# A change to a kernel

A Trainium2 kernel in Tile. Each change is traced through the code before it is run; then its result is given, and at the end why.

## The inputs

From the reference program:

~~~python
D_MODEL = 1024
BATCH = 1
SEQ = 512
DEPTH = 2
CONV_WIDTH = 31
RET_HEADS = 4
RET_QK_DIM = D_MODEL
RET_V_DIM = 2 * D_MODEL
RET_HEAD_QK = RET_QK_DIM // RET_HEADS
RET_HEAD_V = RET_V_DIM // RET_HEADS
RET_CHUNK = 128
ROPE_BASE = 10000.0
FFN_DIM = 2816
FFN_CONV_WIDTH = 3
N_MIXERS = 2
N_CONV_LAYERS = (DEPTH + 1) // 2
N_RET_LAYERS = DEPTH // 2
EPS = 1e-6
kernel_name = "hybrid_conformer_conv_retnet_convffn"
_drawn_inputs = setup_inputs
def setup_inputs(seed: int = 0) -> dict:
    key = jax.random.key(seed)
    ks = jax.random.split(key, 20)
    D, F = D_MODEL, FFN_DIM
    na, nb = N_CONV_LAYERS, N_RET_LAYERS
    def nrm(k, shape, scale):
        return jax.random.normal(k, shape, dtype=jnp.float32) * scale
    ret_in = 2 * RET_QK_DIM + 2 * RET_V_DIM
    return {
        "x": nrm(ks[0], (BATCH, SEQ, D), 1.0),
        "positions": jnp.broadcast_to(jnp.arange(SEQ, dtype=jnp.int32)[None, :], (BATCH, SEQ)),
        "conv_w_in": nrm(ks[1], (na, D, 2 * D), D ** -0.5),
        "conv_dw_w": nrm(ks[2], (na, CONV_WIDTH, D), CONV_WIDTH ** -0.5),
        "conv_dw_b": nrm(ks[3], (na, D), 0.01),
        "conv_ln_g": 1.0 + nrm(ks[4], (na, D), 0.01),
        "conv_ln_b": nrm(ks[5], (na, D), 0.01),
        "conv_w_out": nrm(ks[6], (na, D, D), D ** -0.5),
        "ret_w_in": nrm(ks[7], (nb, D, ret_in), D ** -0.5),
        "ret_gn_g": 1.0 + nrm(ks[8], (nb, RET_V_DIM), 0.01),
        "ret_w_out": nrm(ks[9], (nb, RET_V_DIM, D), RET_V_DIM ** -0.5),
        "ffn_w_in": nrm(ks[10], (DEPTH, D, 2 * F), D ** -0.5),
        "ffn_dw_w": nrm(ks[11], (DEPTH, FFN_CONV_WIDTH, F), FFN_CONV_WIDTH ** -0.5),
        "ffn_dw_b": nrm(ks[12], (DEPTH, F), 0.01),
        "ffn_w_out": nrm(ks[13], (DEPTH, F, D), F ** -0.5),
        "norm_mix_g": 1.0 + nrm(ks[14], (DEPTH, D), 0.01),
        "norm_ffn_g": 1.0 + nrm(ks[15], (DEPTH, D), 0.01),
        "final_g": 1.0 + nrm(ks[16], (D,), 0.01),
    }
def setup_inputs(seed=0):
    import zlib
    import numpy as np
    out = dict(_drawn_inputs(seed))
    spreads = {}
    factors = {'conv_dw_b': 3.586,
     'conv_ln_g': 6.156,
     'conv_ln_b': 6.655,
     'ret_gn_g': 8.0,
     'ffn_dw_b': 7.971,
     'norm_mix_g': 4.522,
     'norm_ffn_g': 5.243,
     'final_g': 5.711}
    for name, (base, spread) in spreads.items():
        noise = np.random.default_rng([zlib.crc32(name.encode()), seed]).standard_normal(out[name].shape)
        drawn = base * np.exp(spread * noise) if base else spread * noise
        out[name] = __import__('jax').numpy.asarray(drawn.astype(out[name].dtype))
    for name, factor in factors.items():
        out[name] = (out[name] * factor).astype(out[name].dtype)
    return out
~~~

## The kernel

This version passes the check below. Lines that stand in the diff are not repeated here, as marked.

~~~python
from contextlib import ExitStack
import numpy as np
import concourse.bass as bass
import concourse.tile as tile
from concourse import mybir
from concourse._compat import with_exitstack
F32 = mybir.dt.float32
F32R = mybir.dt.float32r
I32 = mybir.dt.int32
AF = mybir.ActivationFunctionType
ALU = mybir.AluOpType
PSUM = bass.MemoryType.PSUM
P = 128
D = 1024
S = 512
KD = D // P
NTB = S // P
CW = 31
H = 4
DK = 256
DV = 512
F = 2816
# ... lines 23 to 30 stand in the diff
    v = 0x28BE60DB9391054A7F09D5F47D4D377036D8A5664F10E4107F9458EAF7AEF158
    parts, shift = [], 256
    for i in range(4):
        w = (v >> (shift - 18 - 16 * i)) & (0x3FFFF if i == 0 else 0xFFFF)
        parts.append(float(w) * 2.0 ** (-18 - 16 * i))
    return parts
@with_exitstack
def trunk(ctx, tc, x, positions, conv_w_in, conv_dw_w, conv_dw_b, conv_ln_g, conv_ln_b, conv_w_out,
          ret_w_in, ret_gn_g, ret_w_out, ffn_w_in, ffn_dw_w, ffn_dw_b, ffn_w_out,
          norm_mix_g, norm_ffn_g, final_g, ident_d, decay_d, invf_d, out):
    nc = tc.nc
    pe, act, dve, pool = nc.tensor, nc.scalar, nc.vector, nc.gpsimd
    cp = ctx.enter_context(tc.tile_pool(name="cp", bufs=1))
    wp = ctx.enter_context(tc.tile_pool(name="wp", bufs=1))
    xp = ctx.enter_context(tc.tile_pool(name="xp", bufs=1))
    sp = ctx.enter_context(tc.tile_pool(name="sp", bufs=4))
    pp = ctx.enter_context(tc.tile_pool(name="pp", bufs=8, space=PSUM))
    def psum(name):
        return pp.tile([P, S], F32, tag="ps", name=name)
    descs = []
    def cols(w, r0, nk, c0, ncol):
        descs.append((w[r0:r0 + nk * P, c0:c0 + ncol].rearrange("(k p) c -> p k c", p=P), nk, ncol))
    for c in range(4):
        cols(conv_w_in[0], 0, 8, 256 * c, 256)
        cols(conv_w_in[0], 0, 8, D + 256 * c, 256)
    for g in range(2):
        for kc in range(2):
            cols(conv_w_out[0], 512 * kc, 4, 512 * g, 512)
    def ffn_descs(l):
        for f0, f1 in HALVES:
            for f in range(f0, f1, 2):
                cols(ffn_w_in[l], 0, 8, f * P, 256)
                cols(ffn_w_in[l], 0, 8, F + f * P, 256)
            for g in range(2):
                for f in range(f0, f1, 4):
                    cols(ffn_w_out[l], f * P, min(4, f1 - f), 512 * g, 512)
    ffn_descs(0)
    def qk_descs(h):
        for part in range(2):
            cols(ret_w_in[0], 0, 8, D * part + DK * h, DK)
    def vg_descs(h, part):
        for kc in range(2):
            cols(ret_w_in[0], 512 * kc, 4, 2 * D + 2 * D * part + DV * h, DV)
    def ro_descs(h):
        for g in range(2):
            cols(ret_w_out[0], DV * h, 4, 512 * g, 512)
# ... lines 77 to 85 stand in the diff
    ffn_descs(1)
    state = {"emitted": 0, "used": 0}
    ready = {}
    def emit_weights(i):
        src, nk, ncol = descs[i]
        n = nk * ncol
        raw = wp.tile([P, 2048], F32, tag="wr", bufs=3, name=f"wr{i}")
        rv = raw[:, :n].rearrange("p (k c) -> p k c", k=nk)
        nc.sync.dma_start(rv, src)
        per = 1024 // ncol
        his, los = [], []
        for s in range(0, n, 1024):
            hi = wp.tile([P, 1024], F32R, tag="wh", bufs=4, name=f"wh{i}_{s}")
            lo = wp.tile([P, 1024], F32R, tag="wl", bufs=4, name=f"wl{i}_{s}")
            act.copy(hi, raw[:, s:s + 1024])
            dve.tensor_tensor(out=lo, in0=raw[:, s:s + 1024], in1=hi.bitcast(F32), op=ALU.subtract)
            his.append(hi)
            los.append(lo)
        def at(k, c0, c1):
# ... lines 105 to 115 stand in the diff
        pe.matmul(ps, wh, xh, start=first, stop=False)
        pe.matmul(ps, wl, xh, start=False, stop=False)
        pe.matmul(ps, wh, xl, start=False, stop=last)
    ident = cp.tile([P, P], F32, name="ident")
    act.dma_start(ident, ident_d)
    ones = cp.tile([P, P], F32, name="ones")
    pool.memset(ones, 1.0)
    def row_params(name, srcs):
        n = sum(s.shape[0] for s in srcs)
        dst = cp.tile([P, n], F32, name=name)
        r = sp.tile([P, P], F32, tag="rows", bufs=2, name=name + "r")
        o = 0
        for s in srcs:
            act.dma_start(r[o:o + s.shape[0], :], s)
            o += s.shape[0]
        ps = psum(name + "p")
        pe.transpose(ps[:, :n], r[:n, :], ident[:n, :n])
        act.copy(dst, ps[:, :n])
        return dst
    def rows(ap):
        return ap.rearrange("(r p) -> r p", p=P)
    gains = row_params("gains", [rows(norm_mix_g[0]), rows(norm_mix_g[1]), rows(norm_ffn_g[0]), rows(norm_ffn_g[1]),
                                 rows(conv_dw_b[0]), rows(conv_ln_g[0]), rows(conv_ln_b[0])])
    mix_g = [gains[:, 0:8], gains[:, 8:16]]
    ffn_g = [gains[:, 16:24], gains[:, 24:32]]
    dwb, lng, lnb = gains[:, 32:40], gains[:, 40:48], gains[:, 48:56]
    xT = [cp.tile([P, S], F32, name=f"xT{k}") for k in range(KD)]
    def rsqrt_small(v, n, name):
        t = sp.tile([P, 8], I32, tag="rq_i", name=name + "i")[:, :n]
        y = sp.tile([P, 8], F32, tag="rq_y", name=name + "y")[:, :n]
# ... lines 146 to 171 stand in the diff
        if gain is None:
            act.copy(hi, src)
            dve.tensor_tensor(out=lo, in0=src, in1=hi.bitcast(F32), op=ALU.subtract)
        else:
# ... lines 176 to 255 stand in the diff
        mean = cv.tile([P, S], F32, tag="mean", bufs=1, name="mean")
        act.activation(mean, pmean, AF.Copy, scale=1.0 / D)
# ... lines 258 to 313 stand in the diff
            act.activation(t, t, AF.Silu)
            pool.tensor_tensor(out=t, in0=t, in1=norm.rb, op=ALU.mult)
# ... lines 316 to 321 stand in the diff
    def rotary_tables(rp):
        posi = rp.tile([P, S], I32, tag="r0", name="posi")
        act.dma_start(posi, positions.partition_broadcast(P))
        invf = cp.tile([P, 1], F32, name="invf")
        act.dma_start(invf, invf_d)
        ang = rp.tile([P, S], F32, tag="r1", name="ang")
        pool.tensor_copy(ang, posi)
        pool.tensor_scalar(out=ang, in0=ang, scalar1=invf, scalar2=None, op0=ALU.mult)
        c = [rp.tile([P, S], F32, tag=f"rc{j}", name=f"rc{j}") for j in range(3)]
        dve.tensor_scalar(out=c[0].bitcast(I32), in0=ang.bitcast(I32), scalar1=-65536, scalar2=None, op0=ALU.bitwise_and)
        pool.tensor_tensor(out=ang, in0=ang, in1=c[0], op=ALU.subtract)
        dve.tensor_scalar(out=c[1].bitcast(I32), in0=ang.bitcast(I32), scalar1=-65536, scalar2=None, op0=ALU.bitwise_and)
        pool.tensor_tensor(out=c[2], in0=ang, in1=c[1], op=ALU.subtract)
        q = inv_two_pi_parts()
# ... lines 336 to 384 stand in the diff
                    dve.tensor_tensor(out=a, in0=ps[c], in1=cos, op=ALU.mult)
                    dve.tensor_tensor(out=b, in0=ps[1 - c], in1=sin, op=ALU.mult)
                    pool.tensor_tensor(out=a, in0=a, in1=b, op=ALU.add if c else ALU.subtract)
                    qk.append(split(a, f"qk{h}{part}{c}", ("qkh", "qkl"), rt6))
            return qk
        def ret_vg(h, part):
            res = []
            if part:
                gn = rt.tile([P, DV], F32, tag="gn", bufs=1, name=f"gn{h}")
                act.dma_start(gn, ret_gn_g[:, DV * h:DV * (h + 1)].partition_broadcast(P))
            ps = [psum(f"vg{h}{part}{tb}") for tb in range(NTB)]
            for kc in range(2):
                w = weights()
                for tb in range(NTB):
                    for k in range(4):
                        kk = 4 * kc + k
                        xh, xl = n2.xs[kk]
                        mm3(ps[tb], xh[:, tb * P:(tb + 1) * P], xl[:, tb * P:(tb + 1) * P], *w(k, 0, 512),
                            kk == 0, kk == KD - 1)
            for tb in range(NTB):
                rc = n2.r[:, tb:tb + 1]
                if part == 0:
                    res.append(split(ps[tb], f"v{h}{tb}", ("vh", "vl"), rt6, rc))
                else:
                    g = rt.tile([P, DV], F32, tag="gg", bufs=4, name=f"gg{h}{tb}")
                    act.activation(g, ps[tb], AF.Silu, scale=rc)
                    pool.tensor_tensor(out=g, in0=g, in1=gn, op=ALU.mult)
                    res.append(g)
            return res
        def ret_scores(h, qk):
            (q0, q1, k0, k1) = qk
            dm = rt.tile([P, S], F32, tag="dm", bufs=1, name=f"dm{h}")
            act.dma_start(dm, decay_d[h])
            sc = []
            for j in range(NTB):
                n = S - j * P
                ps = psum(f"sc{h}{j}")
                for d, (q, kk) in enumerate(((q0, k0), (q1, k1))):
                    sl = slice(j * P, (j + 1) * P)
                    mm3(ps[:, :n], kk[0][:, sl], kk[1][:, sl], q[0][:, j * P:], q[1][:, j * P:], d == 0, d == 1)
                t = rt.tile([P, S], F32, tag="sct", bufs=2, name=f"sct{h}{j}")
                dve.tensor_tensor(out=t[:, :n], in0=ps[:, :n], in1=dm[:, :n], op=ALU.mult)
                hi = rt.tile([P, n], F32R, tag=f"sch{j}", bufs=1, name=f"sch{h}{j}")
                lo = rt.tile([P, n], F32R, tag=f"scl{j}", bufs=1, name=f"scl{h}{j}")
                act.copy(hi, t[:, :n])
                dve.tensor_tensor(out=lo, in0=t[:, :n], in1=hi.bitcast(F32), op=ALU.subtract)
                sc.append((hi, lo))
            return sc
        def ret_o(h, sc, v, gg):
            mv = sp.tile([P, NTB, 2], F32, tag="mv", bufs=2, name=f"mv{h}")
            pso = []
            for i in range(NTB):
                ps = psum(f"o{h}{i}")
                for j in range(i + 1):
                    sl = slice((i - j) * P, (i - j + 1) * P)
                    mm3(ps, sc[j][0][:, sl], sc[j][1][:, sl], *v[j], j == 0, j == i)
                st = sp.tile([P, 6], F32, tag="bst", bufs=2, name=f"bst{h}{i}")
                dve.bn_stats(st, ps)
                dve.bn_aggr(mv[:, i, :], st)
                pso.append(ps)
            var = sp.tile([P, NTB], F32, tag="gvar", bufs=2, name=f"gvar{h}")
            dve.tensor_scalar(out=var, in0=mv[:, :, 1], scalar1=EPS, scalar2=None, op0=ALU.add)
            r = rsqrt_small(var, NTB, f"gr{h}")
            nb = sp.tile([P, NTB], F32, tag="gnb", bufs=2, name=f"gnb{h}")
            dve.scalar_tensor_tensor(out=nb, in0=mv[:, :, 0], scalar=-1.0, in1=r, op0=ALU.mult, op1=ALU.mult)
            for i in range(NTB):
                t = rt.tile([P, DV], F32, tag="sct", bufs=2, name=f"on{h}{i}")
                act.activation(t, pso[i], AF.Identity, scale=r[:, i:i + 1], bias=nb[:, i:i + 1])
                pool.tensor_tensor(out=gg[i], in0=gg[i], in1=t, op=ALU.mult)
        def ret_t(h, gg):
            ys = []
            for e in range(4):
                ps = psum(f"yt{h}{e}")
                for i in range(NTB):
                    pe.transpose(ps[:, i * P:(i + 1) * P], gg[i][:, e * P:(e + 1) * P], ident)
                ys.append(split(ps, f"yt{h}{e}", ("yth", "ytl"), rt4))
            return ys
        rt6 = es.enter_context(tc.tile_pool(name="rt6", reuse_waits="tile", bufs=4))
        rt4 = es.enter_context(tc.tile_pool(name="rt4", reuse_waits="tile", bufs=4))
        qk = ret_qk(0)
# ... lines 465 to 480 stand in the diff
        xt = [lp.tile([P, D], F32, name=f"xt{tb}") for tb in range(NTB)]
        fgb = lp.tile([P, D], F32, name="fgb")
# ... lines 483 to 489 stand in the diff
                        ps = psum(f"xo{tb}{kh}")
                        for k in range(4):
                            pe.transpose(ps[:, k * P:(k + 1) * P], xT[4 * kh + k][:, tb * P:(tb + 1) * P], ident)
                        act.copy(xt[tb][:, kh * 512:(kh + 1) * 512], ps)
            nk = len(ys)
            for g in range(2):
                ps = [psum(f"lo{n}{g}{tb}") for tb in range(NTB)]
                for k0 in range(0, nk, 4):
                    w = weights()
                    kn = min(4, nk - k0)
                    for tb in range(NTB):
                        for k in range(kn):
                            yh, yl = ys[k0 + k]
                            mm3(ps[tb], yh[:, tb * P:(tb + 1) * P], yl[:, tb * P:(tb + 1) * P], *w(k, 0, 512),
                                k0 + k == 0, k0 + k == nk - 1)
                for tb in range(NTB):
                    d = xt[tb][:, g * 512:(g + 1) * 512]
                    dve.tensor_tensor(out=d, in0=ps[tb], in1=d, op=ALU.add)
                    if n == 1 and g == 1:
                        for q in range(2):
                            j = xp.tile([P, S], F32, tag="nsq", bufs=2, name=f"junk{tb}{q}")
                            act.activation(j, xt[tb][:, q * 512:(q + 1) * 512], AF.Square, accum_out=ssq[:, tb, q:q + 1])
                        vv = sp.tile([P, 1], F32, tag="fv", name=f"fv{tb}")
                        dve.tensor_tensor(out=vv, in0=ssq[:, tb, 0:1], in1=ssq[:, tb, 1:2], op=ALU.add)
                        dve.tensor_scalar(out=vv, in0=vv, scalar1=1.0 / D, scalar2=EPS, op0=ALU.mult, op1=ALU.add)
                        r = rsqrt_small(vv, 1, f"fr{tb}")
                        dve.scalar_tensor_tensor(out=xt[tb], in0=xt[tb], scalar=r, in1=fgb, op0=ALU.mult, op1=ALU.mult)
                        nc.sync.dma_start(out[0, tb * P:(tb + 1) * P, :], xt[tb])
    assert state["used"] == len(descs)
_INS = ['x', 'positions', 'conv_w_in', 'conv_dw_w', 'conv_dw_b', 'conv_ln_g', 'conv_ln_b', 'conv_w_out',
        'ret_w_in', 'ret_gn_g', 'ret_w_out', 'ffn_w_in', 'ffn_dw_w', 'ffn_dw_b', 'ffn_w_out',
        'norm_mix_g', 'norm_ffn_g', 'final_g']
def _constants():
    ident = np.eye(P, dtype=np.float32)
    gamma = 1.0 - np.exp2(-5.0 - np.arange(H, dtype=np.float64))
    dist = np.arange(S)[None, :] - np.arange(P)[:, None]
    decay = np.where(dist[None] >= 0, gamma[:, None, None] ** np.maximum(dist, 0)[None], 0.0) * DK ** -0.5
    e = np.arange(0, DK, 2, dtype=np.float32) / np.float32(DK)
    invf = np.float32(1.0) / np.power(np.float64(10000.0), e.astype(np.float64)).astype(np.float32)
    return {"ident": ident, "decay": decay.astype(np.float32), "invf": invf.astype(np.float32).reshape(P, 1)}
def kernel(**inputs):
    import concourse.bacc as _bacc
    from concourse.bass_utils import run_bass_kernel_spmd as _run
    nc = _bacc.Bacc("TRN2", target_bir_lowering=False, num_devices=1)
    arrays, args = {}, []
    def give(name, a):
        a = np.ascontiguousarray(a)
        arrays[f"in_{name}_dram"] = a
        args.append(nc.dram_tensor(f"in_{name}_dram", a.shape, mybir.dt.from_np(a.dtype), kind="ExternalInput").ap())
    for name in _INS:
        give(name, inputs[name])
    for name, a in _constants().items():
        give(name, a)
    args.append(nc.dram_tensor("out_0_dram", (1, S, D), F32, kind="ExternalOutput").ap())
    with tile.TileContext(nc, schedule_with_timeline_sim=True) as tc:
        trunk(tc, *args)
    r = _run(nc, [arrays], core_ids=[0])
    return r.results[0]["out_0_dram"]
~~~

## The check

Each version is built for the chip and then run in the instruction-level simulator with its race detector on. The run must end, and the outputs must be finite and agree with the reference within bounds. A version can fail by a data race, a semaphore race, a deadlock, NaN or inf, wrong values, a read of memory that it has not written, or a refusal by the build. The simulator fills memory that was never written with NaN and refuses most reads of bytes that still belong to an earlier tile. Tile gives a tile its slot at its first write; tiles of one tag take their slots in the order in which the code first writes them, while other ready work may be reordered; a deadlock over slots is found when the kernel is built. The race detector takes semaphore waits and drains, with what follows from them, as order. Queue order serves between TensorE's matmuls and transposes, except in the row-tile case below; on another engine it does not order a compute instruction's write after an earlier compute instruction's read, whatever the distance. It also counts as data races, when nothing orders them, two engines on one PSUM bank and 32-partition quadrant, reads included; two matmuls from different row tiles of one tiling mode into one bank and quadrant; and two Pool instructions in which different Q7 cores both read or both write the same 16 partitions, the cores being counted from each operand's start partition. A wait on an engine's compute instruction covers its earlier compute instructions. Most reads of SBUF or PSUM bytes last written under another tensor's name are refused, padding included.

## Change 1, to the kernel above

~~~diff
--- before.py
+++ after.py
@@ -23,8 +23,8 @@
 NF = F // P
 EPS = 1e-6
 HALVES = [(0, 12), (12, 22)]
-N_PE = 4
-N_PL = 7
+N_PE = [0, 4, 4, 4, 4, 4, 8, 10]
+N_PL = [11, 11, 11, 11, 11, 11, 10, 8]
 MAGIC = 12582912.0
 TWO_PI = float(np.float32(6.283185))
 def inv_two_pi_parts():
@@ -77,9 +77,9 @@
     qk_descs(0)
     for h in range(H):
         vg_descs(h, 0)
+        vg_descs(h, 1)
         if h:
             ro_descs(h - 1)
-        vg_descs(h, 1)
         if h + 1 < H:
             qk_descs(h + 1)
     ro_descs(H - 1)
@@ -105,11 +105,13 @@
             o = (k % per) * ncol
             return his[k // per][:, o + c0:o + c1], los[k // per][:, o + c0:o + c1]
         ready[i] = at
+    def weights_ahead(n):
+        while state["emitted"] < min(state["used"] + n, len(descs)):
+            emit_weights(state["emitted"])
+            state["emitted"] += 1
     def weights(ahead=1):
         i = state["used"]
-        while state["emitted"] < min(i + 1 + ahead, len(descs)):
-            emit_weights(state["emitted"])
-            state["emitted"] += 1
+        weights_ahead(1 + ahead)
         state["used"] += 1
         return ready.pop(i)
     def mm3(ps, wh, wl, xh, xl, first, last):
@@ -146,26 +148,32 @@
         c = sp.tile([P, 8], F32, tag="rq_c", name=name + "c")[:, :n]
         dve.tensor_scalar(out=t, in0=v.bitcast(I32), scalar1=1, scalar2=None, op0=ALU.logical_shift_right)
         dve.tensor_scalar(out=y.bitcast(I32), in0=t, scalar1=-1.0, scalar2=float(0x5F3759DF), op0=ALU.mult, op1=ALU.add)
-        for _ in range(4):
+        for _ in range(3):
             dve.scalar_tensor_tensor(out=c, in0=y, scalar=-0.5, in1=y, op0=ALU.mult, op1=ALU.mult)
             dve.tensor_tensor(out=c, in0=c, in1=v, op=ALU.mult)
             dve.scalar_tensor_tensor(out=y, in0=c, scalar=1.5, in1=y, op0=ALU.add, op1=ALU.mult)
         return y
-    def rstd_from(acc, scale, name, bufs=2):
-        ps = psum(name + "s")
-        for tb in range(NTB):
-            pe.matmul(ps[:, tb:tb + 1], acc[:, tb * P:(tb + 1) * P], ones[:, 0:1], start=True, stop=True)
-        v = sp.tile([P, NTB], F32, tag="rs_v", name=name + "v")
-        dve.tensor_scalar(out=v, in0=ps[:, :NTB], scalar1=scale, scalar2=EPS, op0=ALU.mult, op1=ALU.add)
-        r = rsqrt_small(v, NTB, name)
-        pb = psum(name + "b")
-        for tb in range(NTB):
-            dg = sp.tile([P, P], F32, tag="diag", name=f"{name}d{tb}")
-            dve.tensor_scalar(out=dg, in0=ident, scalar1=r[:, tb:tb + 1], scalar2=None, op0=ALU.mult)
-            pe.matmul(pb[:, tb * P:(tb + 1) * P], ones, dg, start=True, stop=True)
-        rb = xp.tile([P, S], F32, tag="rbc", bufs=bufs, name=name + "r")
-        act.copy(rb, pb)
-        return r, rb
+    class Rstd:
+        def __init__(self, name):
+            self.name = name
+        def stats(self, acc):
+            name = self.name
+            ps = psum(name + "s")
+            for tb in range(NTB):
+                pe.transpose(ps[:, tb * P:(tb + 1) * P], acc[:, tb * P:(tb + 1) * P], ident)
+            v = sp.tile([P, NTB], F32, tag="rs_v", name=name + "v")
+            dve.tensor_reduce(out=v, in_=ps.rearrange("p (t f) -> p t f", f=P), axis=mybir.AxisListType.X, op=ALU.add)
+            dve.tensor_scalar(out=v, in0=v, scalar1=1.0 / D, scalar2=EPS, op0=ALU.mult, op1=ALU.add)
+            self.r = rsqrt_small(v, NTB, name)
+        def bcast(self):
+            name = self.name
+            dg = xp.tile([P, NTB, P], F32, tag="nsq", bufs=2, name=name + "d")
+            dve.tensor_tensor(out=dg, in0=ident[:, None, :].to_broadcast([P, NTB, P]),
+                              in1=self.r[:, :, None].to_broadcast([P, NTB, P]), op=ALU.mult)
+            pb = psum(name + "b")
+            pe.matmul(pb, ones, dg.rearrange("p t f -> p (t f)"), start=True, stop=True)
+            self.rb = xp.tile([P, S], F32, tag="rbc", bufs=2, name=name + "r")
+            act.copy(self.rb, pb)
     def split(src, name, tags, hp, gain=None):
         hi = hp.tile([P, S], F32R, tag=tags[0], name=name + "h")
         lo = hp.tile([P, S], F32R, tag=tags[1], name=name + "l")
@@ -176,80 +184,134 @@
             act.activation(hi, src, AF.Copy, scale=gain)
             dve.scalar_tensor_tensor(out=lo, in0=src, scalar=gain, in1=hi.bitcast(F32), op0=ALU.mult, op1=ALU.subtract)
         return hi, lo
-    class Norm:
+    class Norm(Rstd):
         def __init__(self, gain, name):
-            self.gain, self.name, self.xs = gain, name, []
+            super().__init__(name)
+            self.gain, self.xs = gain, []
             self.acc = xp.tile([P, S], F32, tag="nacc", bufs=1, name=name + "acc")
         def add(self, k):
             self.xs.append(split(xT[k], f"{self.name}x{k}", ("xh", "xl"), xp8, self.gain[:, k:k + 1]))
-            if k == 0:
-                act.activation(self.acc, xT[k], AF.Square)
-            else:
-                sq = xp.tile([P, S], F32, tag="nsq", bufs=2, name=f"{self.name}sq{k}")
-                act.activation(sq, xT[k], AF.Square)
-                pool.tensor_tensor(out=self.acc, in0=self.acc, in1=sq, op=ALU.add)
-        def finish(self):
-            self.r, self.rb = rstd_from(self.acc, 1.0 / D, self.name)
-            return self
+            square_into(self.acc, xT[k], k, self.name)
+        def stats(self):
+            super().stats(self.acc)
+    def square_into(acc, src, k, name):
+        if k == 0:
+            act.activation(acc, src, AF.Square)
+        else:
+            sq = xp.tile([P, S], F32, tag="nsq", bufs=2, name=f"{name}sq{k}")
+            act.activation(sq, src, AF.Square)
+            (pool if k < KD - 1 else dve).tensor_tensor(out=acc, in0=acc, in1=sq, op=ALU.add)
     xp8 = ctx.enter_context(tc.tile_pool(name="xp8", bufs=8))
+    def proj_out(ins, name, norm):
+        nk = len(ins)
+        for g in range(2):
+            ps = [psum(f"{name}{g}_{c}") for c in range(4)]
+            for k0 in range(0, nk, 4):
+                w = weights()
+                kn = min(4, nk - k0)
+                for c in range(4):
+                    for k in range(kn):
+                        mm3(ps[c], *w(k, c * P, (c + 1) * P), *ins[k0 + k],
+                            k0 + k == 0, k0 + k == nk - 1)
+            for c in range(4):
+                m = 4 * g + c
+                dve.tensor_tensor(out=xT[m], in0=ps[c], in1=xT[m], op=ALU.add)
+                if norm is not None:
+                    norm.add(m)
+    PAD = CW - 1
     with ExitStack() as es:
         cv = es.enter_context(tc.tile_pool(name="cv", reuse_waits="tile", bufs=2))
-        xin = []
+        xin, xps = [], [psum(f"xn{k}") for k in range(KD)]
         for tb in range(NTB):
             t = cv.tile([P, D], F32, tag="xin", bufs=4, name=f"xin{tb}")
             nc.sync.dma_start(t, x[0, tb * P:(tb + 1) * P, :])
             xin.append(t)
-        n0 = Norm(mix_g[0], "n0")
-        for k in range(KD):
-            ps = psum(f"xt{k}")
-            for tb in range(NTB):
-                pe.transpose(ps[:, tb * P:(tb + 1) * P], xin[tb][:, k * P:(k + 1) * P], ident)
-            (act.copy if k % 2 else dve.tensor_copy)(xT[k], ps)
-            n0.add(k)
-        n0.finish()
+        weights_ahead(2)
+        ss0 = sp.tile([P, NTB, 2], F32, tag="ss0", bufs=1, name="ss0")
+        v0 = sp.tile([P, NTB], F32, tag="v0", bufs=1, name="v0")
+        for tb in range(NTB):
+            t = xin[tb]
+            xn = cv.tile([P, D], F32, tag="xnn", bufs=2, name=f"xnn{tb}")
+            act.activation(xn[:, :512], t[:, :512], AF.Square, accum_out=ss0[:, tb, 0:1])
+            dve.tensor_tensor(out=xn[:, 512:], in0=t[:, 512:], in1=t[:, 512:], op=ALU.mult)
+            dve.tensor_reduce(out=ss0[:, tb, 1:2], in_=xn[:, 512:], axis=mybir.AxisListType.X, op=ALU.add)
+            v = v0[:, tb:tb + 1]
+            dve.tensor_tensor(out=v, in0=ss0[:, tb, 0:1], in1=ss0[:, tb, 1:2], op=ALU.add)
+            dve.tensor_scalar(out=v, in0=v, scalar1=1.0 / D, scalar2=EPS, op0=ALU.mult, op1=ALU.add)
+            r = rsqrt_small(v, 1, f"n0{tb}")
+            dve.tensor_scalar(out=xn, in0=t, scalar1=r, scalar2=None, op0=ALU.mult)
+            for k in range(KD):
+                pe.transpose(xps[k][:, tb * P:(tb + 1) * P], xn[:, k * P:(k + 1) * P], ident)
+        x0 = [split(xps[k], f"n0x{k}", ("xh", "xl"), xp8, mix_g[0][:, k:k + 1]) for k in range(KD)]
         dwr = conv_dw_w[0].rearrange("t (k p) -> (t k) p", p=P)
         dw = [row_params("dwA", [dwr[0:124]]), row_params("dwB", [dwr[124:248]])]
         def tap(t, k):
             r = t * KD + k
             return dw[r // 124][:, r % 124:r % 124 + 1]
-        PAD = CW - 1
-        cs = []
-        pmean = None
-        for i in range(KD):
-            if i % 2 == 0:
-                wa = weights(ahead=2)
-                wg = weights(ahead=2)
-            sl = slice((i % 2) * P, (i % 2) * P + P)
-            pg, pa = psum(f"cg{i}"), psum(f"ca{i}")
-            for ps, w in ((pg, wg), (pa, wa)):
-                for k in range(KD):
-                    mm3(ps, *w(k, sl.start, sl.stop), *n0.xs[k], k == 0, k == KD - 1)
+        cs, hps, pls, paccs = {}, {}, {}, {}
+        def conv_mm(i, which):
+            ps = psum(f"c{which}{i}")
+            w = wts[which]
+            o = (i % 2) * P
+            for k in range(KD):
+                mm3(ps, *w(k, o, o + P), *x0[k], k == 0, k == KD - 1)
+            return ps
+        def conv_glu(i, pg, pa):
             g = cv.tile([P, S], F32, tag="cgr", name=f"cgr{i}")
-            dve.tensor_tensor(out=g, in0=pg, in1=n0.rb, op=ALU.mult)
-            act.activation(g, g, AF.Sigmoid)
-            pool.tensor_tensor(out=g, in0=g, in1=n0.rb, op=ALU.mult)
-            hp = cv.tile([P, PAD + S], F32, tag="hp", name=f"hp{i}")
+            act.activation(g, pg, AF.Sigmoid)
+            hp = cv.tile([P, PAD + S], F32, tag="hp", bufs=4, name=f"hp{i}")
             pool.memset(hp[:, :PAD], 0.0)
             dve.tensor_tensor(out=hp[:, PAD:], in0=pa, in1=g, op=ALU.mult)
-            pacc = psum(f"cacc{i}")
-            t = 0
-            for t in range(N_PE):
-                dg = cv.tile([P, P], F32, tag="dwd", bufs=4, name=f"dwd{i}_{t}")
-                act.activation(dg, ident, AF.Copy, scale=tap(t, i))
-                pe.matmul(pacc, dg, hp[:, t:t + S], start=t == 0, stop=t == N_PE - 1)
-            pl = cv.tile([P, S], F32, tag="pla", name=f"pla{i}")
-            for n, t in enumerate(range(N_PE, N_PE + N_PL)):
+            hps[i] = hp
+        def conv_pool_taps(i):
+            hp = hps[i]
+            pl = cv.tile([P, S], F32, tag="pla", bufs=2, name=f"pla{i}")
+            pls[i] = pl
+            for n in range(N_PL[i]):
+                t = N_PE[i] + n
                 if n == 0:
                     act.activation(pl, hp[:, t:t + S], AF.Identity, scale=tap(t, i), bias=dwb[:, i:i + 1])
                 else:
                     tm = cv.tile([P, S], F32, tag="plt", bufs=3, name=f"plt{i}_{t}")
                     act.activation(tm, hp[:, t:t + S], AF.Copy, scale=tap(t, i))
                     pool.tensor_tensor(out=pl, in0=pl, in1=tm, op=ALU.add)
-            for t in range(N_PE + N_PL, CW):
-                dve.scalar_tensor_tensor(out=pacc, in0=hp[:, t:t + S], scalar=tap(t, i), in1=pacc, op0=ALU.mult, op1=ALU.add)
+        def conv_pe_taps(i):
+            hp = hps[i]
+            paccs[i] = psum(f"cacc{i}")
+            for t in range(N_PE[i]):
+                dg = cv.tile([P, P], F32, tag="dwd", bufs=4, name=f"dwd{i}_{t}")
+                act.activation(dg, ident, AF.Copy, scale=tap(t, i))
+                pe.matmul(paccs[i], dg, hp[:, t:t + S], start=t == 0, stop=t == N_PE[i] - 1)
+        def conv_dve_taps(i):
+            hp, pacc = hps[i], paccs[i]
+            for t in range(N_PE[i] + N_PL[i], CW):
+                if t == 0:
+                    dve.tensor_scalar(out=pacc, in0=hp[:, t:t + S], scalar1=tap(t, i), scalar2=None, op0=ALU.mult)
+                else:
+                    dve.scalar_tensor_tensor(out=pacc, in0=hp[:, t:t + S], scalar=tap(t, i), in1=pacc, op0=ALU.mult, op1=ALU.add)
             c = cv.tile([P, S], F32, tag="cs", bufs=8, name=f"cs{i}")
-            dve.tensor_tensor(out=c, in0=pacc, in1=pl, op=ALU.add)
-            cs.append(c)
+            dve.tensor_tensor(out=c, in0=pacc, in1=pls[i], op=ALU.add)
+            cs[i] = c
+        wts = {}
+        for i in range(KD):
+            if i % 2 == 0:
+                wts["a"] = weights(ahead=2)
+                wts["g"] = weights(ahead=2)
+            pg = conv_mm(i, "g")
+            if i:
+                conv_pe_taps(i - 1)
+            pa = conv_mm(i, "a")
+            conv_glu(i, pg, pa)
+            if i:
+                conv_dve_taps(i - 1)
+            conv_pool_taps(i)
+        conv_pe_taps(KD - 1)
+        conv_dve_taps(KD - 1)
+        for k in range(KD):
+            ps = psum(f"xt{k}")
+            for tb in range(NTB):
+                pe.transpose(ps[:, tb * P:(tb + 1) * P], xin[tb][:, k * P:(k + 1) * P], ident)
+            act.copy(xT[k], ps)
         pmean = psum("cmean")
         for i in range(KD):
             pe.matmul(pmean, ones, cs[i], start=i == 0, stop=i == KD - 1)
@@ -258,56 +320,43 @@
         acc = xp.tile([P, S], F32, tag="nacc", bufs=1, name="lnacc")
         for i in range(KD):
             (pool if i % 4 == 3 else dve).tensor_tensor(out=cs[i], in0=cs[i], in1=mean, op=ALU.subtract)
-            if i == 0:
-                act.activation(acc, cs[i], AF.Square)
-            else:
-                sq = xp.tile([P, S], F32, tag="nsq", bufs=2, name=f"lnsq{i}")
-                act.activation(sq, cs[i], AF.Square)
-                pool.tensor_tensor(out=acc, in0=acc, in1=sq, op=ALU.add)
-        _, rb = rstd_from(acc, 1.0 / D, "ln")
+            square_into(acc, cs[i], i, "ln")
+        ln = Rstd("ln")
+        ln.stats(acc)
+        ln.bcast()
         zs = []
         for i in range(KD):
-            (pool if i % 4 == 3 else dve).tensor_tensor(out=cs[i], in0=cs[i], in1=rb, op=ALU.mult)
+            (pool if i % 4 == 3 else dve).tensor_tensor(out=cs[i], in0=cs[i], in1=ln.rb, op=ALU.mult)
             act.activation(cs[i], cs[i], AF.Silu, scale=lng[:, i:i + 1], bias=lnb[:, i:i + 1])
             zs.append(split(cs[i], f"z{i}", ("xh", "xl"), xp8))
-        def proj_out(ins, name, norm):
-            nk = len(ins)
-            for g in range(2):
-                ps = [psum(f"{name}{g}_{c}") for c in range(4)]
-                for k0 in range(0, nk, 4):
-                    w = weights()
-                    kn = min(4, nk - k0)
-                    for c in range(4):
-                        for k in range(kn):
-                            mm3(ps[c], *w(k, c * P, (c + 1) * P), *ins[k0 + k],
-                                k0 + k == 0, k0 + k == nk - 1)
-                for c in range(4):
-                    m = 4 * g + c
-                    dve.tensor_tensor(out=xT[m], in0=ps[c], in1=xT[m], op=ALU.add)
-                    if norm is not None:
-                        norm.add(m)
         n1 = Norm(ffn_g[0], "n1")
         proj_out(zs, "co", n1)
-        n1.finish()
     fr = [ffn_dw_w[l].rearrange("t (k p) -> (t k) p", p=P) for l in range(2)]
     fw = [row_params(f"fw{l}", [fr[l], rows(ffn_dw_b[l])]) for l in range(2)]
-    def ffn_half(fp, l, norm, f0, f1):
-        ys = []
-        for f in range(f0, f1):
+    def ffn_half(fp, l, norm, f0, f1, hooks=(), side=None):
+        ys, wt, mid = [], {}, {}
+        hooks = list(hooks)
+        def mm(f):
             if f % 2 == 0:
-                wa = weights()
-                wu = weights()
-            sl = slice((f % 2) * P, (f % 2) * P + P)
-            pa, pu = psum(f"fa{l}_{f}"), psum(f"fu{l}_{f}")
-            for ps, w in ((pa, wa), (pu, wu)):
+                wt["a"] = weights()
+                wt["u"] = weights()
+            o = (f % 2) * P
+            mid[f] = []
+            for which in "au":
+                ps = psum(f"f{which}{l}_{f}")
                 for k in range(KD):
-                    mm3(ps, *w(k, sl.start, sl.stop), *norm.xs[k], k == 0, k == KD - 1)
+                    mm3(ps, *wt[which](k, o, o + P), *norm.xs[k], k == 0, k == KD - 1)
+                mid[f].append(ps)
+                if hooks:
+                    hooks.pop(0)()
+        def evac(f):
+            pa, pu = mid.pop(f)
+            def wc(j):
+                return fw[l][:, j * NF + f:j * NF + f + 1]
             ap = fp.tile([P, 2 + S], F32, tag="ap", bufs=2, name=f"ap{l}_{f}")
             pool.memset(ap[:, :2], 0.0)
             dve.tensor_tensor(out=ap[:, 2:], in0=pa, in1=norm.rb, op=ALU.mult)
             t = fp.tile([P, S], F32, tag="ft", bufs=3, name=f"ft{l}_{f}")
-            def wc(j):
-                return fw[l][:, j * NF + f:j * NF + f + 1]
             act.activation(t, ap[:, 2:], AF.Identity, scale=wc(2), bias=wc(3))
             dve.scalar_tensor_tensor(out=t, in0=ap[:, 1:1 + S], scalar=wc(1), in1=t, op0=ALU.mult, op1=ALU.add)
             dve.scalar_tensor_tensor(out=t, in0=ap[:, 0:S], scalar=wc(0), in1=t, op0=ALU.mult, op1=ALU.add)
@@ -316,6 +365,13 @@
             y = fp.tile([P, S], F32, tag="fy", bufs=2, name=f"fy{l}_{f}")
             dve.tensor_tensor(out=y, in0=pu, in1=t, op=ALU.mult)
             ys.append(split(y, f"y{l}_{f}", ("yh", "yl"), fp))
+            if side is not None:
+                next(side, None)
+        mm(f0)
+        for f in range(f0 + 1, f1):
+            mm(f)
+            evac(f - 1)
+        evac(f1 - 1)
         return ys
     cos = cp.tile([P, S], F32, name="cos")
     sin = cp.tile([P, S], F32, name="sin")
@@ -336,49 +392,58 @@
         turn = rp.tile([P, S], F32, tag="r2", name="turn")
         p = rp.tile([P, S], F32, tag="r0", name="prod")
         n = rp.tile([P, S], F32, tag="r1", name="near")
-        def reduce(dst, src):
+        def turns(dst, src):
             pool.tensor_scalar(out=n, in0=src, scalar1=MAGIC, scalar2=-MAGIC, op0=ALU.add, op1=ALU.add)
             pool.tensor_tensor(out=dst, in0=src, in1=n, op=ALU.subtract)
+        yield
         first = True
         for j, parts in ((0, 4), (1, 3), (2, 3)):
             for i in reversed(range(parts)):
                 pool.tensor_scalar(out=p, in0=c[j], scalar1=q[i], scalar2=None, op0=ALU.mult)
                 if (i, j) == (0, 0):
-                    reduce(p, p)
+                    turns(p, p)
                 if first:
-                    reduce(turn, p)
+                    turns(turn, p)
                     first = False
                 else:
-                    reduce(p, p)
+                    turns(p, p)
                     pool.tensor_tensor(out=turn, in0=turn, in1=p, op=ALU.add)
-        reduce(turn, turn)
+                yield
+        turns(turn, turn)
         act.activation(sin, turn, AF.Sin, scale=TWO_PI)
         pool.tensor_scalar(out=turn, in0=turn, scalar1=0.25, scalar2=None, op0=ALU.add)
-        reduce(turn, turn)
+        turns(turn, turn)
         act.activation(cos, turn, AF.Sin, scale=TWO_PI)
     with ExitStack() as es:
         fp = es.enter_context(tc.tile_pool(name="f0", reuse_waits="tile", bufs=12))
         rp = es.enter_context(tc.tile_pool(name="rot", reuse_waits="tile", bufs=1))
         n2 = Norm(mix_g[1], "n2")
+        rot = rotary_tables(rp)
         for n, (f0, f1) in enumerate(HALVES):
-            ys = ffn_half(fp, 0, n1, f0, f1)
-            if n == 0:
-                rotary_tables(rp)
+            ys = ffn_half(fp, 0, n1, f0, f1, () if n else (n1.stats, n1.bcast), None if n else rot)
             proj_out(ys, f"fo{n}", n2 if n else None)
-        n2.finish()
+        for _ in rot:
+            pass
     with ExitStack() as es:
         rt = es.enter_context(tc.tile_pool(name="rt", reuse_waits="tile", bufs=2))
         n3 = Norm(ffn_g[1], "n3")
-        pool.tensor_tensor(out=cos, in0=cos, in1=n2.rb, op=ALU.mult)
-        pool.tensor_tensor(out=sin, in0=sin, in1=n2.rb, op=ALU.mult)
+        def fold():
+            pool.tensor_tensor(out=cos, in0=cos, in1=n2.rb, op=ALU.mult)
+            pool.tensor_tensor(out=sin, in0=sin, in1=n2.rb, op=ALU.mult)
+        hooks = [n2.stats, n2.bcast, fold]
         def ret_qk(h):
-            qk = []
+            qk, pss = [], []
             for part in range(2):
                 w = weights()
                 ps = [psum(f"qk{h}{part}{c}") for c in range(2)]
+                pss.append(ps)
                 for c in range(2):
                     for k in range(KD):
                         mm3(ps[c], *w(k, c * P, (c + 1) * P), *n2.xs[k], k == 0, k == KD - 1)
+                    if hooks:
+                        hooks.pop(0)()
+            for part in range(2):
+                ps = pss[part]
                 for c in range(2):
                     a = rt.tile([P, S], F32, tag="rta", bufs=2, name=f"rta{h}{part}{c}")
                     b = rt.tile([P, S], F32, tag="rtb", bufs=2, name=f"rtb{h}{part}{c}")
@@ -465,16 +530,15 @@
         ys = None
         for h in range(H):
             v = ret_vg(h, 0)
-            if h:
-                proj_out(ys, f"ro{h - 1}", None)
             sc = ret_scores(h, qk)
             gg = ret_vg(h, 1)
             ret_o(h, sc, v, gg)
+            if h:
+                proj_out(ys, f"ro{h - 1}", None)
             if h + 1 < H:
                 qk = ret_qk(h + 1)
             ys = ret_t(h, gg)
         proj_out(ys, f"ro{H - 1}", n3)
-        n3.finish()
     with ExitStack() as es:
         fp = es.enter_context(tc.tile_pool(name="f1", reuse_waits="tile", bufs=12))
         lp = es.enter_context(tc.tile_pool(name="lp", reuse_waits="tile", bufs=1))
@@ -483,7 +547,7 @@
         act.dma_start(fgb, final_g.partition_broadcast(P))
         ssq = sp.tile([P, NTB, 2], F32, tag="ssq", bufs=1, name="ssq")
         for n, (f0, f1) in enumerate(HALVES):
-            ys = ffn_half(fp, 1, n3, f0, f1)
+            ys = ffn_half(fp, 1, n3, f0, f1, () if n else (n3.stats, n3.bcast))
             if n == 0:
                 for tb in range(NTB):
                     for kh in range(2):
~~~

### Trace

1. Hunks in order.
- Constants: `N_PE`, `N_PL` become per-block lists.
- Descriptors: `vg_descs(h, 1)` moves before `ro_descs(h - 1)`.
- `weights_ahead(n)` is split out; tags wr (3), wh and wl (4 each).
- `rsqrt_small` goes from 4 to 3 iterations; `Rstd.stats` transposes and reduces; `bcast` takes tag nsq and one 512-wide matmul.
- `Norm` inherits from `Rstd`, `square_into` is split out, `proj_out` moves; the last add goes to DVE.
- Conv: eight `xps` PSUM tiles, tag xnn, `hp` bufs 4, pipelined taps, `xT` filled after the conv.
- `ffn_half`: hooks, `mm(f)` ahead of `evac(f - 1)`.
- The rotary tables become a generator; `fold` becomes a hook in `ret_qk`.
- Retention loop: `proj_out` moves after `ret_o`; the `finish` calls go.

2. Does weight use match the descriptors? Descriptors: qk0, then per head v, g, ro(h-1), qk(h+1), and last ro3. Use: `ret_qk(0)`, `ret_vg(h, 0)`, `ret_vg(h, 1)`, `proj_out`, `ret_qk(h + 1)`. The orders agree. `weights_ahead(1 + ahead)` gives min(used+1+ahead, len), the old bound.

3. Can the wh slots cycle in the conv? Each descriptor holds 2048 values, so 2 wh tiles, and 4 slots hold 2 descriptors. `weights_ahead(2)` writes descriptors 0 and 1. At i=0, `ahead=2` emits 2 and 3, whose ACT copies need the slots of 0 and 1, released after the i=1 matmuls. Those matmuls read `x0` and descriptors 0 and 1. The ACT work between them (Sigmoid, `dwd`) carries other tags and may run first. The old loop also emitted descriptors 0 to 3 before its first matmul, with ACT work behind them. In `mm(f)` for even f, `wt["u"] = weights()` emits the next descriptor. Its slot frees after `mm(f+1)`, which needs two PSUM slots that `evac` frees under the tags ap, ft, fy, yh. No wh write lies on that path.

4. PSUM at the start, tag ps with 8 slots. Trace order of first writes: `gainsp`, xn0..xn7 at tb=0, then `dwAp`, `dwBp`, cg0. `gainsp` is released by `act.copy(dst, ps[:, :n])`, which needs only its transpose, the row DMAs and the `ident` DMA. The eight `xps` tiles release at `split(xps[k], ...)`, which needs tb=3. For xnn (2 slots), tile 2 waits for the tb=0 transposes, which need only their eight slots. The tags xh and xl have 8 slots for 8 tiles. Inside `split`, ACT reads `src`, then DVE reads `src` and `hi`, so the dependency on `hi` separates the two readers of the bank.

5. Normalisation of x. `Square` writes `xn[:, :512]` with its accumulator into `ss0[:, tb, 0:1]`. DVE writes the other half and reduces it into `ss0[:, tb, 1:2]`. Both are written before `v` reads them. `xn = t * r` then overwrites all 1024 columns, with tokens on partitions and r of shape [P,1]. The transposes give features on partitions, and the gain is applied per partition. `x0` is fully normalised, so dropping both `rb` products in `conv_glu` is right: h = pa · sigmoid(pg).

6. Tap cover for t in 0..30.
- i=0: PE has none, ACT/Pool take 0..10, DVE takes `range(0 + 11, 31)`, that is 11..30.
- i=1: PE 0..3, ACT/Pool 4..14, DVE 15..30.
- i=6: 0..7, 8..17, 18..30.
- i=7: 0..9, 10..17, 18..30.
Every tap is assigned once.

7. Who first writes `paccs[0]`? `conv_pe_taps(0)`, called at loop i=1, runs `paccs[i] = psum(f"cacc{i}")` and then `for t in range(N_PE[i])` with `N_PE[0] = 0`. No matmul is traced, so cacc0 has no writer there. `conv_dve_taps(0)` starts at t = 11. The initialising branch is `if t == 0:`, and t=11 does not take it; no t in 11..30 does. The first instruction on the tile is `dve.scalar_tensor_tensor(out=pacc, in0=hp[:, t:t + S], scalar=tap(t, i), in1=pacc, ...)`, which reads `pacc` as `in1`. Nothing has written those 2 KiB per partition under the name cacc0. By then gainsp, xn0..7, dwAp, dwBp, cg0, ca0, cg1 and ca1 have been written: 15 tiles on 8 slots, so every bank has been used. The slot cacc0 receives holds an earlier tile's bytes, and the simulator refuses that read. This happens on every schedule. For i ≥ 1 the matmul with `start=t == 0` writes all 512 columns first. The Trainium skill, "PSUM — Partial Sum Buffer", says VectorE may take one tensor input from PSUM; here only `in1` is, so the operand form is legal.

8. Conv slots. At the steady state cg(i), cacc(i-1), ca(i) and perhaps cacc(i-2) are live, under 8. For pla (2 slots): pla2 needs pla0, which is freed by the final add of `conv_dve_taps(0)`, traced earlier. The four `xin` tiles now live until the `xt{k}` transposes, and bufs=4 holds them. `xT[k]` is written by `act.copy` before `proj_out` reads it.

9. SBUF of pool cv per partition: xin 16384, xnn 8192, cgr 4096, hp 4×2176=8704, pla 4096, plt 6144, dwd 2048, cs 16384, mean 2048, total 68096 B. Permanent pools: wp 24576+32768, xp8 32768, xT 16384, cos and sin 4096, xp 10240, small tiles about 4 KiB, roughly 125000 B. The sum is near 193000 B against about 208 KiB (212992 B), per the Trainium skill, "SBUF — State Buffer". It fits.

10. `Rstd`. The transpose of `acc` puts tokens on partitions. Reducing [P,4,128] along X gives v[p, tb], the same values as the old matmul with ones. `dg[p,t,f] = ident[p,f]·r[p,t]`, and ones·dg gives r of token t·128+f, 512 columns in one bank. Three Newton steps take an error of 3.4e-2 to 1.7e-3, 4.6e-6 and fp32 rounding.

11. Hooks. `n1.stats` and `n1.bcast` fire inside `mm(0)`, before `evac(0)` reads `norm.rb`. Live PSUM: fa0, stats, fu0, bcast, fa1, fu1, six tiles. For nacc (1 slot): n2acc is first written in `proj_out` "fo1", after `n1.stats`; n3acc in "ro3", after `n2.stats`. In `ret_qk(0)` the three hooks fire at (0,0), (0,1), (1,0), before the rotary products read `cos`. For rbc (2 slots): n2's tile takes ln's, n3's takes n1's, both long released.

12. Generator and retention. There are 1+10 yields and 12 evacs in half 0, so the twelfth `next` runs the sin/cos tail. With yth at 4 slots, `ret_t(h)` writes after `proj_out` of head h-1 has read the old four. The four `pso` tiles are freed inside `ret_o`, before `proj_out` needs four more.

13. Weighing. No slot cycle or space excess is found to stop the build. The read in step 7 is certain and lies in conv block 0, ahead of all later work. The version should stop at the read of cacc0, which holds another tile's data, before any NaN or wrong value reaches an output.

Verdict before the run: it reads memory that it has not written, or goes out of bounds (chance of passing: 3 in 100).

### Result

The version read memory that it had not written, or went out of bounds.

~~~text
RuntimeError: Attempt to read data for psum tensor cacc0_430 (id: 15) accessed memory that's potentially conflicting with
  - xn0_100 (line 49, id: 2)
  - dwAp_289 (line 49, id: 10)
~~~

## Trying a fix

Step 7 found this fault. The message's psum tensor cacc0_430 (id: 15) is that step's paccs[0]; xn0_100 (id: 2) and dwAp_289 (id: 10), both at line 49, left bytes in its slot. Block 0's first DVE tap must overwrite; other blocks must keep accumulating.

~~~diff
--- before.py
+++ after.py
@@ -286,5 +286,5 @@
             hp, pacc = hps[i], paccs[i]
             for t in range(N_PE[i] + N_PL[i], CW):
-                if t == 0:
+                if t == N_PL[i]:
                     dve.tensor_scalar(out=pacc, in0=hp[:, t:t + S], scalar1=tap(t, i), scalar2=None, op0=ALU.mult)
                 else:
~~~

For block 0 the DVE range starts at 11, which equals N_PL[0], so tensor_scalar writes all 512 columns before any read. Blocks 1 to 7 start at 15 or 18, above their N_PL of 11, 10 or 8, so their matmul sums stay. Tap cover, slots and space are unchanged. The open risk is a fault later in the conv, the hooks or the retention reorder, which the early stop would have hidden; the trace found none. Chance of passing: 87 in 100.

The patched version passed the check.

The run confirms that nothing later in the program fails the check; the patched version was not run on a chip. The patch cures the fault: block 0's first DVE tap now writes the accumulator. It gives up no overlap and no part of the change. "Block 0's first DVE tap must overwrite" is too strong, since a zeroing write ahead of it would also serve. No hunk was tested alone.

## Why change 1 failed

The rule comes from the code: an accumulator needs a plain write before its first read-modify-write. In the original kernel `N_PE = 4`, so the matmul with `start=t == 0` wrote all 512 columns first. A matmul still does so in blocks 1 to 7.

A chip would be harmed too (not run): the Trainium skill, "PSUM — Partial Sum Buffer", states that nothing resets PSUM data within a process, so the stale values would be added into `cs[0]`.

The trace in hindsight. Step 7 decided it, and its 15 tiles recount as 1 + 8 + 2 + 4. One detail of step 3 is false: it lists `dwd` among the ACT work ahead of the i=1 matmuls, but `conv_pe_taps(0)` traces no `dwd` tile when `N_PE[0] = 0`; the step's conclusion stands. Step 9 rested on a guess, "small tiles about 4 KiB"; its 68096 B recounts, and the failing version was built and ran, which settles space and the slot cycles of steps 3, 4, 8, 11 and 12. The patched version differs in one line, so three Newton steps and the hook order meet the check's bounds in the simulator. The trace named no second fault, and the run showed none.

To carry over. When a fixed split of taps between engines becomes a per-block list, run each entry, above all a zero, and find which instruction first writes the shared accumulator. Test an initialising branch against the loop's real start index.
